# A change to a kernel

A Trainium2 kernel in raw Bass. Each change is traced through the code before it is run; then its result is given, and at the end why.

## The inputs

From the reference program:

~~~python
D_MODEL = 1024
BATCH = 1
SEQ = 2048
DEPTH = 2
GRID_W = 64
CTX_LEN = 256
HEAD_DIM = 64
N_Q_HEADS = 12
N_KV_HEADS = 4
Q_PER_KV = N_Q_HEADS // N_KV_HEADS
ATTN_W = N_Q_HEADS * HEAD_DIM
KV_W = N_KV_HEADS * HEAD_DIM
ROPE_THETA = 10000.0
ROPE_PAIRS = HEAD_DIM // 4
Q_BLOCK = 128
N_FGROUPS = 4
FGROUP_W = 64
FNET_W = N_FGROUPS * FGROUP_W
EVEN_MIX_W = ATTN_W + FNET_W
EVEN_IN_W = 2 * ATTN_W + 2 * KV_W + 2 * FNET_W
EVEN_SPLITS = [ATTN_W, 2 * ATTN_W, 2 * ATTN_W + KV_W, 2 * ATTN_W + 2 * KV_W, 2 * ATTN_W + 2 * KV_W + FNET_W]
MLSTM_HEADS = 4
MLSTM_HEAD_DIM = 256
MLSTM_W = MLSTM_HEADS * MLSTM_HEAD_DIM
CHUNK = 128
N_GATES = 4 * MLSTM_HEADS
ODD_IN_W = 5 * MLSTM_W + N_GATES
ODD_SPLITS = [MLSTM_W, 2 * MLSTM_W, 3 * MLSTM_W, 4 * MLSTM_W, 5 * MLSTM_W]
N_EVEN = (DEPTH + 1) // 2
N_ODD = DEPTH // 2
ALPHA = (2.0 * DEPTH) ** 0.25
BETA = (8.0 * DEPTH) ** -0.25
EPS = 1e-6
kernel_name = 'hybrid_gqa_fnet_mlstm_prefix_dit'
_drawn_inputs = setup_inputs
def setup_inputs(seed: int = 0) -> dict:
    key = jax.random.key(seed)
    ks = jax.random.split(key, 17)
    nrm = lambda k, shape, std: jax.random.normal(k, shape, jnp.float32) * std
    lin = jnp.linspace(3.0, 6.0, MLSTM_HEADS, dtype=jnp.float32)
    zer = jnp.zeros((MLSTM_HEADS,), jnp.float32)
    gate_base = jnp.concatenate([zer, lin, zer, lin])
    return {
        'x': nrm(ks[0], (BATCH, SEQ, D_MODEL), 1.0),
        'c': nrm(ks[1], (BATCH, D_MODEL), 1.0),
        'ctx': nrm(ks[2], (BATCH, CTX_LEN, D_MODEL), 1.0),
        'c_ctx': nrm(ks[3], (D_MODEL,), 1.0),
        'ada_w': nrm(ks[4], (DEPTH, D_MODEL, 3 * D_MODEL), 0.5 * D_MODEL ** -0.5),
        'ada_b': nrm(ks[5], (DEPTH, 3 * D_MODEL), 0.02),
        'post_ln_gain': 1.0 + nrm(ks[6], (DEPTH, D_MODEL), 0.02),
        'post_ln_bias': nrm(ks[7], (DEPTH, D_MODEL), 0.02),
        'even_w_in': nrm(ks[8], (N_EVEN, D_MODEL, EVEN_IN_W), D_MODEL ** -0.5),
        'even_q_gain': 1.0 + nrm(ks[9], (N_EVEN, HEAD_DIM), 0.02),
        'even_k_gain': 1.0 + nrm(ks[10], (N_EVEN, HEAD_DIM), 0.02),
        'even_f_gain': 1.0 + nrm(ks[11], (N_EVEN, N_FGROUPS, FGROUP_W), 0.02),
        'even_w_fmix': nrm(ks[12], (N_EVEN, N_FGROUPS, FGROUP_W, FGROUP_W), FGROUP_W ** -0.5),
        'even_w_out': nrm(ks[13], (N_EVEN, EVEN_MIX_W, D_MODEL), BETA * EVEN_MIX_W ** -0.5),
        'odd_w_in': nrm(ks[14], (N_ODD, D_MODEL, ODD_IN_W), D_MODEL ** -0.5),
        'odd_gate_bias': gate_base + nrm(ks[15], (N_ODD, N_GATES), 0.1),
        'odd_w_out': nrm(ks[16], (N_ODD, MLSTM_W, D_MODEL), BETA * MLSTM_W ** -0.5),
    }
def setup_inputs(seed=0):
    import zlib
    import numpy as np
    out = dict(_drawn_inputs(seed))
    spreads = {}
    factors = {'even_q_gain': 8.0, 'even_k_gain': 8.0, 'even_f_gain': 21.807}
    for name, (base, spread) in spreads.items():
        noise = np.random.default_rng([zlib.crc32(name.encode()), seed]).standard_normal(out[name].shape)
        drawn = base * np.exp(spread * noise) if base else spread * noise
        out[name] = __import__('jax').numpy.asarray(drawn.astype(out[name].dtype))
    for name, factor in factors.items():
        out[name] = (out[name] * factor).astype(out[name].dtype)
    return out
~~~

## The kernel

This version passes the check below. Parts that the changes do not touch are left out, as marked.

~~~python
from contextlib import ExitStack
import numpy as np
import concourse.bass as bass
from concourse import mybir
F32 = mybir.dt.float32
F32R = mybir.dt.float32r
ALU = mybir.AluOpType
ACT = mybir.ActivationFunctionType
AX = mybir.AxisListType
P = 128
D = 1024
KD = D // P
# ... lines 13 to 15 left out
CT = CTX // P
# ... lines 17 to 20 left out
QPK = NQ // NKV
# ... lines 22 to 34 left out
class Memory:
# ... lines 36 to 39 left out
    def ps(self, name, shape=(P, 512)):
        return self.stack.enter_context(self.nc.psum_tensor(name, list(shape), F32))
    def sem(self, name, count=None):
        new = [self.nc.alloc_semaphore(name if count is None else f"{name}{i}") for i in range(count or 1)]
        self.sems += new
        return new[0] if count is None else new
# ... lines 46 to 56 left out
class Steps:
    def __init__(self, eng, sem, base=0):
        self.eng, self.sem, self.base, self.n = eng, sem, base, 0
# ... lines 60 to 62 left out
    def wait(self):
        self.eng.wait_ge(self.sem, self.base + self.n)
def modulation(nc, m, a, s, keep):
# ... lines 66 to 92 left out
    with nc.Block() as block:
# ... lines 94 to 105 left out
        def _(act):
            act.wait_ge(small, 64)
            nc.scalar.activation(sil[:], ct[:], ACT.Silu).then_inc(silu_done, 1)
            for n, (l, src, h) in enumerate(rows):
# ... lines 110 to 159 left out
def normalised(nc, m, layer, x_src, mod, h_hi, h_lo, first, count, ident):
# ... lines 161 to 174 left out
    hi_done, lo_done, ready = m.sem(tag + "hi", 2), m.sem(tag + "lo", 2), m.sem(tag + "ready")
    with nc.Block() as block:
# ... lines 177 to 183 left out
        def _(dve):
# ... lines 185 to 197 left out
            def modulate(n, p, v):
                dve.wait_ge(mcol_done, n + 1)
                dve.wait_ge(tr_done[p], v + 1)
                dve.wait_ge(lo_done[p], v)
# ... lines 202 to 217 left out
        def _(pool):
# ... lines 219 to 226 left out
            def low_part(n, p, v):
                pool.wait_ge(hi_done[p], v + 1)
                nc.gpsimd.tensor_tensor(h_lo[:, :, n, :], hf[:, p], h_hi[:, :, n, :].bitcast(F32), ALU.subtract).then_inc(lo_done[p], 1)
# ... lines 230 to 238 left out
        def _(act):
            act.wait_ge(ready, 1)
            nc.scalar.activation(warm[:], half[:], ACT.Identity).then_inc(warm_done, 1)
            with act.Fori(0, count // 2) as v:
                for p in range(2):
                    act.wait_ge(mcol_done, 2 * v + p + 1)
                    act.wait_ge(tr_done[p], v + 1)
                    act.wait_ge(lo_done[p], v)
                    for k in range(KD // 2, KD):
                        ins = nc.scalar.activation(hf[:, p, k, :], tp[p][:, k // 4, (k % 4) * P:(k % 4 + 1) * P],
                                                   ACT.Identity, bias=mcol[:, p, 0, k:k + 1], scale=mcol[:, p, 1, k:k + 1])
# ... lines 250 to 267 left out
def projected(nc, m, tag, w_src, out, h_hi, h_lo, wbuf, chunks, first, tiles, gates=None):
# ... lines 269 to 273 left out
    w_ld, hi_done, lo_done = m.sem(tag + "w_ld"), m.sem(tag + "w_hi"), m.sem(tag + "w_lo")
# ... lines 275 to 277 left out
    if gates is not None:
# ... lines 279 to 281 left out
        spans = [(t0, min(4, nt - t0)) for t0 in range(0, nt, 4)]
# ... lines 283 to 288 left out
    with nc.Block() as block:
# ... lines 290 to 300 left out
        def _(act):
# ... lines 302 to 304 left out
            def load(c, v, p):
                act.wait_ge(lo_done, c)
# ... lines 307 to 312 left out
        def _(pool):
            def split(c, v, p):
                pool.wait_ge(w_ld, 16 * c + 16)
                pool.wait_ge(hi_done, c + 1)
                nc.gpsimd.tensor_tensor(wlo[:, p], wst[:], whi[:, p].bitcast(F32), ALU.subtract).then_inc(lo_done, 1)
            over_chunks(pool, split)
        @block.vector
        def _(dve):
            if gates is not None:
# ... lines 322 to 325 left out
                for i, (t0, n) in enumerate(spans):
                    dve.wait_ge(g_mm, i + 1)
                    nc.vector.tensor_scalar(graw[:, (first + t0) * P:(first + t0 + n) * P], gacc[i % 2][:, 0:n * P], gbias[:], None, ALU.add).then_inc(g_out, 1)
# ... lines 329 to 339 left out
        def _(pe):
            if gates is not None:
                pe.wait_ge(g_split, 2)
                for i, (t0, n) in enumerate(spans):
                    if i >= 2:
                        pe.wait_ge(g_out, i - 1)
                    for k in range(KD):
                        mm = split_mm(nc, gacc[i % 2][:, 0:n * P], wg_hi[:, k, :], wg_lo[:, k, :],
                                      h_hi[:, k, t0:t0 + n, :].rearrange("p t n -> p (t n)"), h_lo[:, k, t0:t0 + n, :].rearrange("p t n -> p (t n)"),
                                      k == 0, k == KD - 1)
                    mm.then_inc(g_mm, 1)
            def products(c, v, p):
                pe.wait_ge(lo_done, c + 1)
# ... lines 353 to 359 left out
def projections(nc, m, a, s, keep, layer, graw):
    ncols = (W0_COLS, W1_COLS)[layer]
    x_src, w_src, out = ((a["x"], a["w0"], s["proj0"]), (s["x1"], a["w1"], s["proj1"]))[layer]
    for part, (first, count) in enumerate(PARTS):
# ... lines 364 to 386 left out
def wait(eng, sem, base, n):
    if not (isinstance(n, int) and n <= 0):
        eng.wait_ge(sem, base + n)
def heads(nc, m, a, s, keep, kres, vres):
# ... lines 391 to 411 left out
    hi_done, lo_done = m.sem("hd_hi_done"), m.sem("hd_lo_done")
# ... lines 413 to 415 left out
    with nc.Block() as block:
# ... lines 417 to 464 left out
                    nc.gpsimd.tensor_tensor(rs[:], ss[:], eps[:], ALU.add).then_inc(ready, 1)
                    pool.wait_ge(ready, n + 3)
                    nc.gpsimd.tensor_tensor(rs[:], rs[:], half[:], ALU.pow).then_inc(rs_done, 1)
                    pool.wait_ge(nrm_done, n + 1)
                    pool.wait_ge(rot_done, n)
                    for i in range(2):
                        nc.gpsimd.tensor_tensor(prod[:, 2 + i], nrm[:, :, 32:64], rope[:, p, 1 - i, :].unsqueeze(1).broadcast_to([P, NHD, 32]), ALU.mult).then_inc(prod_done, 1)
        @block.vector
        def _(dve):
            dve.wait_ge(const, 32)
            nc.vector.tensor_scalar(gq[:], gq[:], float(HD) ** 0.5, None, ALU.mult).then_inc(const, 1)
            nc.vector.tensor_scalar(gf[:], gf[:], float(HD) ** 0.5, None, ALU.mult).then_inc(const, 1)
            dve.wait_ge(const, 34)
            with dve.Fori(0, NT // 2) as v:
                for p in range(2):
                    n = 2 * v + p
                    K = 5
                    c = Steps(dve, chain, n * K)
                    dve.wait_ge(sq_done, n + 1)
                    nc.vector.tensor_reduce(ss[:], sq[:].rearrange("p (h d) -> p h d", d=HD), AX.X, ALU.add).then_inc(ss_done, 1)
                    dve.wait_ge(rs_done, n + 1)
                    dve.wait_ge(prod_done, 2 * n)
                    c.did(nc.vector.tensor_tensor(nrm[:], raw[:, p, 0:bq].rearrange("p (h d) -> p h d", d=HD), rs[:, 0:NHD].unsqueeze(2).broadcast_to([P, NHD, HD]), ALU.mult))
                    c.wait()
                    nc.vector.tensor_tensor(nrm[:], nrm[:], gq[:].rearrange("p (h d) -> p h d", d=HD), ALU.mult).then_inc(nrm_done, 1)
                    dve.wait_ge(un_stored[p], 16 * v)
                    c.did(nc.vector.tensor_tensor(un[:, p].rearrange("p (h d) -> p h d", d=HD), raw[:, p, C_U:C_GATE].rearrange("p (h d) -> p h d", d=HD),
                                                  rs[:, C_U // HD:].unsqueeze(2).broadcast_to([P, FW // HD, HD]), ALU.mult))
                    dve.wait_ge(nrm_done, n + 1)
                    for i in range(2):
                        c.did(nc.vector.tensor_tensor(prod[:, i], nrm[:, :, 0:32], rope[:, p, i, :].unsqueeze(1).broadcast_to([P, NHD, 32]), ALU.mult))
                    c.wait()
                    nc.vector.tensor_tensor(un[:, p], un[:, p], gf[:], ALU.mult).then_inc(un_done, 1)
                    dve.wait_ge(prod_done, 2 * n + 2)
                    c.did(nc.vector.tensor_tensor(rot[:, p, :, 0:32], prod[:, 0], prod[:, 2], ALU.subtract))
                    nc.vector.tensor_tensor(rot[:, p, :, 32:64], prod[:, 1], prod[:, 3], ALU.add).then_inc(rot_done, 1)
                    assert c.n == K
                    dve.wait_ge(hi_done, 3 * n + 1)
                    nc.vector.tensor_tensor(vres[:, n, :, HD:P], raw[:, p, C_V:C_U].rearrange("p (h d) -> p h d", d=HD), vres[:, n, :, 0:HD].bitcast(F32), ALU.subtract).then_inc(raw_used[p], 1)
                    dve.wait_ge(hi_done, 3 * n + 3)
                    dve.wait_ge(rot_done, n + 1)
                    nc.vector.tensor_tensor(parts[:, 0:NQ, HD:P], rot[:, p, 0:NQ, :], parts[:, 0:NQ, 0:HD].bitcast(F32), ALU.subtract).then_inc(lo_done, 1)
                    for i in range(2):
                        nc.vector.tensor_tensor(parts[:, NHD:, i * HD:(i + 1) * HD], rot[:, p, NQ:NHD, :], parts[:, NQ:NHD, 0:HD].bitcast(F32), ALU.subtract).then_inc(lo_done, 1)
                    for g in (1, 3):
                        dve.wait_ge(tr_done[g], n + 1)
                        src = tp[g][:].rearrange("p (h n) -> p h n", n=P)
                        dst = qt[:, p, 4 * g:4 * g + 4, :] if g < 3 else kres[:, 4 * (g - 3):4 * (g - 3) + 4, bass.ds(n * P, P)]
                        nc.vector.tensor_copy(dst, src).then_inc(tr_out[g], 1)
        @block.tensor
        def _(pe):
            with pe.Fori(0, NT // 2) as v:
                for p in range(2):
                    n = 2 * v + p
                    pe.wait_ge(lo_done, 3 * n + 3)
                    for g in range(NGR):
                        pe.wait_ge(tr_out[g], n)
                        for i in range(4):
                            tr = nc.tensor.transpose(tp[g][:, i * P:(i + 1) * P], parts[:, 4 * g + i, :].bitcast(F32), ident[:])
                        tr.then_inc(tr_done[g], 1)
def attention(nc, m, a, s, keep, kres, vres, tag, q0, nq, nk):
    groups = [(4 * b, min(4, nk - 4 * b)) for b in range((nk + 3) // 4)]
    G, M = len(groups), QPK * nq
    V = M // 2
    q = m.sb(tag + "q", [P, 2, P], F32R)
    e = m.sb(tag + "e", [P, 2, nk * P])
    e_hi = m.sb(tag + "e_hi", [P, nk, 2, P], F32R)
    e_lo = m.sb(tag + "e_lo", [P, nk, 2, P], F32R)
    vcur = m.sb(tag + "vcur", [P, nk, P], F32R)
    mx = m.sb(tag + "mx", [P, G + 1])
    nbias = m.sb(tag + "nbias", [P, 2])
    esum = m.sb(tag + "esum", [P, 2, G])
    tot = m.sb(tag + "tot", [P, 2])
    rden = m.sb(tag + "rden", [P, 2])
    ot = m.sb(tag + "ot", [P, 2, P])
    o = m.sb(tag + "o", [P, 2, HD])
    fold = m.sb(tag + "fold", [P, P])
    sc = [m.ps(tag + f"sc{b}") for b in range(G)]
    tp = [m.ps(tag + f"tp{i}") for i in range(2)]
    acc = m.ps(tag + "acc")
# ... lines 545 to 556 stand in the diff
            before(g)
            for p in range(2):
                body(g, p, p, 0)
            if V > 2:
                with eng.Fori(1, V - 1) as v:
                    for p in range(2):
                        body(g, 2 * v + p, p, v)
            for p in range(2):
                body(g, M - 2 + p, p, V - 1)
            after(g)
    none = lambda g: None
    fixed = lambda i: isinstance(i, int)
    is_last = lambda i: fixed(i) and i == M - 1
    in_first = lambda i: fixed(i) and i < 2
    with nc.Block() as block:
        @block.sync
        def _(sp):
            sp.dma_start(fold[:], a["fold"]).then_inc(fold_ld, 16)
            def load(g, i, p):
                sp.dma_start(q[:, p, :].bitcast(F32), s["q"][QPK * g + i // nq, i % nq + q0]).then_inc(q_ld[p], 16)
            def store(g, i, p):
                sp.wait_ge(o_done, g * M + i + 1)
                sp.dma_start(s["attn"][bass.ds((i % nq + q0) * P, P), bass.ds((QPK * g + i // nq) * HD, HD)], o[:, p, :]).then_inc(stored[p], 16)
            def before(g):
                for p in range(2):
                    load(g, p, p)
            def body(g, i, p, v):
                if not (fixed(i) and i >= M - 2):
                    sp.wait_ge(s_done, (g * M + i + 1) * G)
                    load(g, i + 2, p)
                if p == 1 and not in_first(i):
                    for k in range(2):
                        store(g, i - 3 + k, k)
            def after(g):
                for k in range(2):
                    store(g, M - 2 + k, k)
            over_heads(sp, before, body, after)
            for p in range(2):
                sp.wait_ge(stored[p], 16 * V * NKV)
        @block.scalar
        def _(act):
            def hi(g, i, p, v, b):
                t0, w = groups[b]
                act.wait_ge(t_done, (g * M + i) * G + b + 1)
                wait(act, pv_done, (g * V + v - 1) * G, b + 1 if not in_first(i) else 0)
                nc.scalar.activation(e_hi[:, t0:t0 + w, p, :], tp[(p * G + b) % 2][:, 0:w * P].rearrange("p (t n) -> p t n", n=P), ACT.Copy).then_inc(hi_done, 1)
            def out(g, v):
                act.wait_ge(pv_done, (g * V + v + 1) * G)
# ... lines 605 to 621 stand in the diff
            dve.wait_ge(fold_ld, 16)
            def maximum(g, i, b):
                dve.wait_ge(s_done, (g * M + i) * G + b + 1)
                nc.vector.reduce_max(mx[:, b:b + 1], sc[b][:, 0:groups[b][1] * P], AX.X).then_inc(mx_done, 1)
            def bias(g, i, p):
                n = (g * M + i) * (G + 1)
                dve.wait_ge(mx_done, n + G)
                nc.vector.reduce_max(mx[:, G:G + 1], mx[:, 0:G], AX.X).then_inc(mx_done, 1)
                dve.wait_ge(mx_done, n + G + 1)
                nc.vector.tensor_scalar(nbias[:, p:p + 1], mx[:, G:G + 1], -scale, None, ALU.mult).then_inc(bias_done, 1)
            def lo(g, i, p, b):
# ... lines 633 to 647 stand in the diff
            def before(g):
                nc.vector.tensor_copy(vcur[:], vres[:, 0:nk, g, :].bitcast(F32)).then_inc(v_done, 1)
                for b in range(G):
# ... lines 651 to 665 stand in the diff
            pe.wait_ge(fold_ld, 16)
            def scores(g, i, p, v, b):
                t0, w = groups[b]
                if b == 0:
                    pe.wait_ge(q_ld[p], 16 * (g * V + v + 1))
                wait(pe, e_done, (g * M + i - 1) * G, b + 1 if not (fixed(i) and i == 0) else 0)
                for k in range(2):
                    mm = nc.tensor.matmul(sc[b][:, 0:w * P], q[:, p, :], kres[:, g + NKV * k, t0 * P:(t0 + w) * P], start=(k == 0), stop=(k == 1))
                mm.then_inc(s_done, 1)
            def turned(g, i, p, b):
                t0, w = groups[b]
                pe.wait_ge(e_done, (g * M + i) * G + b + 1)
                wait(pe, lo_done, (g * M + i) * G - 1, b if not (fixed(i) and i * G + b < 2) else 0)
                for t in range(w):
                    mm = nc.tensor.transpose(tp[(p * G + b) % 2][:, t * P:(t + 1) * P], e[:, p, (t0 + t) * P:(t0 + t + 1) * P], keep["ident"][:])
                mm.then_inc(t_done, 1)
            def values(g, v, b):
                t0, w = groups[b]
                pe.wait_ge(lo_done, (g * M + 2 * v + 1) * G + b + 1)
                if b == 0:
                    pe.wait_ge(v_done, g + 1)
                    pe.wait_ge(o_done, g * M + 2 * v)
                for t in range(t0, t0 + w):
                    nc.tensor.matmul(acc[:, 0:2 * P], vcur[:, t, :], e_hi[:, t].rearrange("p a n -> p (a n)"), start=(t == 0), stop=False)
                    mm = nc.tensor.matmul(acc[:, 0:2 * P], vcur[:, t, :], e_lo[:, t].rearrange("p a n -> p (a n)"), start=False, stop=(t == nk - 1))
                mm.then_inc(pv_done, 1)
            def folded(g, v):
                pe.wait_ge(ot_done, g * V + v + 1)
                for p in range(2):
                    mm = nc.tensor.matmul(acc[:, (2 + p) * P:(3 + p) * P], ot[:, p, :], fold[:], start=True, stop=True)
                mm.then_inc(fold_done, 1)
            def before(g):
# ... lines 698 to 715 stand in the diff
def fourier(nc, m, a, s, keep):
    jobs = ((0, CT, "dft_ctx"), (CT, LT, "dft_lat"))
    H = LT // 2
    u = m.sb("fo_u", [P, NT, FW])
    ev, od = m.sb("fo_ev", [P, H - 1, FW]), m.sb("fo_od", [P, H - 1, FW])
    z = m.sb("fo_z", [P, H + 1 + 2, 3, FW])
    tabs = [m.sb("fo_" + name, [P, 2, R, P]) for _, R, name in jobs]
    head_tab, mix = m.sb("fo_head", [P, 2, P]), m.sb("fo_mix", [P, 2, P])
    g12 = m.sb("fo_g", [P, 2, 2, P])
    yt = m.sb("fo_yt", [P, 2, 4, P])
    o = m.sb("fo_o", [P, 2, FW])
    pg, py, po = m.ps("fo_pg"), [m.ps(f"fo_py{i}") for i in range(2)], [m.ps(f"fo_po{i}") for i in range(2)]
    ld, chain, z_done = m.sem("fo_ld"), m.sem("fo_chain"), m.sem("fo_z_done")
    g_mm, g_done = m.sem("fo_g_mm"), m.sem("fo_g_done")
    y_mm, y_out, o_mm, o_out, stored = m.sem("fo_y_mm"), m.sem("fo_y_out"), m.sem("fo_o_mm"), m.sem("fo_o_out"), m.sem("fo_stored", 2)
    outs = [(j, R, r, (H + 1 + r if j == 0 else min(r, R - r)), j == 1 and r > H) for j, (_, R, _) in enumerate(jobs) for r in range(R)]
    with nc.Block() as block:
        @block.sync
        def _(sp):
            sp.dma_start(head_tab[:], a["dft_head"].rearrange("c p n -> p c n")).then_inc(ld, 16)
            sp.dma_start(mix[:], a["fmix"].rearrange("c p n -> p c n")).then_inc(ld, 16)
            sp.dma_start(u[:], s["un"].rearrange("(t p) n -> p t n", p=P)).then_inc(ld, 16)
            for tab, (_, _, name) in zip(tabs, jobs):
                sp.dma_start(tab[:], a[name]).then_inc(ld, 16)
            for n, (j, R, r, _, _) in enumerate(outs):
                sp.wait_ge(o_out, n + 1)
                rows = s["four"][0:CTX] if j == 0 else s["four"][CTX:T]
                sp.dma_start(rows.rearrange("(m r) c -> r m c", r=R)[r], o[:, n % 2, :]).then_inc(stored[n % 2], 16)
            for i in range(2):
                sp.wait_ge(stored[i], 16 * (len(outs) // 2))
        @block.vector
        def _(dve):
            dve.wait_ge(ld, 80)
            c = Steps(dve, chain)
            c.did(nc.vector.tensor_tensor(z[:, H + 1, 0, :], u[:, 0], u[:, 1], ALU.add))
            c.did(nc.vector.tensor_tensor(z[:, H + 2, 0, :], u[:, 0], u[:, 1], ALU.subtract))
            x = u[:, CT:]
            c.did(nc.vector.tensor_tensor(ev[:], x[:, 1:H], x[:, LT - 1:H:-1], ALU.add))
            c.did(nc.vector.tensor_tensor(od[:], x[:, 1:H], x[:, LT - 1:H:-1], ALU.subtract))
            for r in range(H + 1):
                c.did(nc.vector.tensor_tensor(z[:, r, 0, :], x[:, 0], x[:, H], ALU.add if r % 2 == 0 else ALU.subtract))
            c.did(nc.vector.memset(z[:, 0:H + 1:H, 1:3, :], 0.0))
            for i in range(1, H):
                c.wait()
                for r in range(H + 1):
                    co = float(np.cos(2 * np.pi * ((i * r) % LT) / LT))
                    c.did(nc.vector.scalar_tensor_tensor(z[:, r, 0, :], ev[:, i - 1], co, z[:, r, 0, :], ALU.mult, ALU.add))
                for r in range(1, H):
                    si = -float(np.sin(2 * np.pi * ((i * r) % LT) / LT))
                    if i == 1:
                        c.did(nc.vector.tensor_scalar(z[:, r, 1, :], od[:, 0], si, None, ALU.mult))
                    else:
                        c.did(nc.vector.scalar_tensor_tensor(z[:, r, 1, :], od[:, i - 1], si, z[:, r, 1, :], ALU.mult, ALU.add))
            c.wait()
            nc.vector.tensor_scalar(z[:, 1:H, 2, :], z[:, 1:H, 1, :], -1.0, None, ALU.mult).then_inc(z_done, 1)
            for n in range(len(outs)):
                dve.wait_ge(o_mm, n + 1)
                if n >= 2:
                    dve.wait_ge(stored[n % 2], 16 * (n // 2))
                nc.vector.tensor_copy(o[:, n % 2, :], po[n % 2][:, 0:FW]).then_inc(o_out, 1)
        @block.scalar
        def _(act):
            act.wait_ge(g_mm, 1)
            nc.scalar.activation(g12[:], pg[:].rearrange("p (c h n) -> p c h n", c=2, h=2), ACT.Copy).then_inc(g_done, 1)
            for n in range(len(outs)):
                act.wait_ge(y_mm, n + 1)
                if n >= 2:
                    act.wait_ge(o_mm, n - 1)
                nc.scalar.activation(yt[:, n % 2], py[n % 2][:].rearrange("p (c n) -> p c n", c=4), ACT.Copy).then_inc(y_out, 1)
        @block.tensor
        def _(pe):
            pe.wait_ge(ld, 80)
            for c in range(2):
                for h in range(2):
                    mm = nc.tensor.matmul(pg[:, (2 * c + h) * P:(2 * c + h + 1) * P], head_tab[:, c, :], mix[:, h, :], start=True, stop=True)
            mm.then_inc(g_mm, 1)
            pe.wait_ge(z_done, 1)
            def mixed(n):
                pe.wait_ge(y_out, n + 1)
                if n == 0:
# ... lines 796 to 802 left out
            for n, (j, R, r, slot, conj) in enumerate(outs):
# ... lines 804 to 806 left out
                re, im, nim = (z[:, slot, i, :] for i in range(3))
                if conj:
                    im, nim = nim, im
                for h in range(2):
                    cols = slice(h * P, (h + 1) * P)
                    for c, terms in enumerate((((re, co), (im, si)), ((re, si), (nim, co)))):
# ... lines 813 to 815 left out
                        for i, (lhs, rhs) in enumerate(terms):
# ... lines 817 to 821 left out
def mixer_out(nc, m, a, s, keep, layer, out):
    L0 = layer == 0
    tag = f"mo{layer}_"
    t0 = 0 if L0 else CT
    N = NT - t0
# ... lines 827 to 845 left out
    sg_done, tr_done, hi_done, lo_done = m.sem(tag + "sg_done"), m.sem(tag + "tr"), m.sem(tag + "hi"), m.sem(tag + "lo")
# ... lines 847 to 850 left out
    def over_turns(eng, before, body, after=None):
# ... lines 852 to 861 left out
    def tile(fn, n, p, v, step):
        q = (p + step) % 2
        w = v + (p + step - q) // 2
        if not isinstance(n, int) or 0 <= n + step < N:
            fn(n + step, q, w)
    first = lambda n: isinstance(n, int) and n == 0
    with nc.Block() as block:
        @block.sync
        def _(sp):
# ... lines 871 to 874 left out
            def inputs(n, p, v):
                sp.wait_ge(y_done[p], v)
                rows = bass.ds((n + t0) * P, P)
# ... lines 878 to 885 left out
            def residual(n, p, v):
                sp.wait_ge(x_used[p], v)
                sp.dma_start(x[:, p, :], x_src[bass.ds((n + t0) * P, P), :]).then_inc(x_ld[p], 16)
# ... lines 889 to 900 left out
        def _(act):
            act.wait_ge(const, 16 * (4 if L0 else 3))
            fn = ACT.Silu if L0 else ACT.Sigmoid
            def gates(n, p, v):
# ... lines 905 to 907 left out
                nc.scalar.activation(sg[:], ins[:, p, NIN // 2:NIN, :], fn).then_inc(sg_done, 1)
# ... lines 909 to 953 left out
        def _(dve):
# ... lines 955 to 961 left out
            def post(n, p, v):
# ... lines 963 to 973 left out
                c.wait()
# ... lines 975 to 978 left out
                c.wait()
# ... lines 980 to 995 left out
            def low_part(n, p, v):
                dve.wait_ge(hi_done, n + 1)
                nc.vector.tensor_tensor(y_lo[:, p], tp[p][:].rearrange("p a (k n) -> p (a k) n", n=P), y_hi[:, p].bitcast(F32), ALU.subtract).then_inc(lo_done, 1)
# ... lines 999 to 1008 left out
        def _(pe):
            def products(n, p):
                if first(n):
                    pe.wait_ge(w_lo, 2)
                pe.wait_ge(lo_done, n + 1)
# ... lines 1014 to 1019 left out
            def turned(n, p, v):
                pe.wait_ge(y_done[p], v + 1)
                if not (isinstance(n, int) and n < 2):
                    pe.wait_ge(lo_done, n - 1)
                for k in range(KD):
                    tr = nc.tensor.transpose(tp[p][:, k // 4, (k % 4) * P:(k % 4 + 1) * P], y[:, p, k * P:(k + 1) * P], keep["ident"][:])
                tr.then_inc(tr_done, 1)
            def body(n, p, v):
                tile(turned, n, p, v, 1)
                products(n, p)
            over_turns(pe, lambda: turned(0, 0, 0), body)
    m.end()
def gate_rows(nc, m, a, keep, graw, mrow, cols, dec):
    R = NR
# ... lines 1034 to 1037 left out
    tot, amax, tot_t, amax_t, m_t, m_in_t, m_in, m_last = (small(n) for n in ("tot", "amax", "tot_t", "amax_t", "m_t", "m_in_t", "m_in", "m_last"))
# ... lines 1039 to 1046 left out
    blocks = [(i, t0, min(4, NT - t0)) for i in range(2) for t0 in range(0, NT, 4)]
    ch = lambda ap: ap.rearrange("p (c n) -> p c n", n=P)
    bc = lambda ap: ap.unsqueeze(2).broadcast_to([R, NT, P])
    with nc.Block() as block:
# ... lines 1051 to 1058 left out
        def _(act):
            nc.scalar.activation(tmp[:], graw[64:64 + R, :], ACT.Abs).then_inc(s_done, 1)
            act.wait_ge(s_done, 1)
            nc.scalar.activation(tmp[:], tmp[:], ACT.Exp, scale=-1.0).then_inc(s_done, 1)
            act.wait_ge(s_done, 2)
            nc.scalar.activation(tmp[:], tmp[:], ACT.Ln, bias=1.0).then_inc(s_done, 1)
            for n, (dst, sc) in enumerate(((arrs[0][64:64 + R, :], 1.0), (arrs[1][0:R, :], 1.0), (arrs[1][64:64 + R, :], -1.0), (decr[0:R, :], 1.0))):
                act.wait_ge(diff_done, n + 1)
                nc.scalar.activation(dst, dst, ACT.Exp, scale=sc).then_inc(s_done, 1)
        @block.vector
        def _(dve):
            c = Steps(dve, v_done)
            def do(ins):
                c.did(ins)
                c.wait()
# ... lines 1074 to 1088 left out
            for dst, src in ((tot, cum), (amax, cmax)):
                do(V.tensor_copy(dst[FW_, :], src[FW_, P - 1::P]))
                do(V.tensor_copy(dst[BW_, :], src[BW_, 0::P]))
            for dst, src in ((tot_t, tot), (amax_t, amax)):
# ... lines 1093 to 1111 left out
            for n, (i, t0, w) in enumerate(blocks):
                dve.wait_ge(tr_done, n + 1)
                src = tp[n % 2][:, 0:w * P].rearrange("p (t g r) -> p t g r", g=4, r=32)
                for t in range(w):
                    V.tensor_copy(cols[:, t0 + t, i], src[:, t, :, 0:MH]).then_inc(tr_out, 1)
# ... lines 1117 to 1119 left out
        def _(pe):
            out_n = 0
            for n, (i, t0, w) in enumerate(blocks):
                if n == 0:
                    pe.wait_ge(scaled, 1)
                if i == 1 and t0 == 0:
# ... lines 1126 to 1128 left out
                for t in range(w):
                    tr = nc.tensor.transpose(tp[n % 2][:, t * P:(t + 1) * P], arrs[i][:, (t0 + t) * P:(t0 + t + 1) * P], keep["ident"][:])
# ... lines 1131 to 1136 left out
def mlstm(nc, m, a, s, keep, mrow, cols, dec):
    VC = MD + 2
# ... lines 1139 to 1147 left out
    inter, total = m.sb("ml_inter", [P, 2, VC]), m.sb("ml_total", [P, 2, VC])
# ... lines 1149 to 1156 left out
    col_done, tr_done, tr_out, sc_mm, mx_mm = (m.sem("ml_" + x) for x in ("col", "tr", "tr_out", "sc", "mx"))
    dw_done, sw_done, in_mm, st_mm, up_mm, vw_done = (m.sem("ml_" + x) for x in ("dw", "sw", "in", "st", "up", "vw"))
    inter_done, total_done, den_done, h_done, up_half, up_done = (m.sem("ml_" + x) for x in ("inter", "total", "den", "h", "up_half", "up_done"))
# ... lines 1160 to 1165 left out
    with nc.Block() as block:
# ... lines 1167 to 1186 left out
        def _(pool):
            nc.gpsimd.memset(vb[:, :, :, :, MD:MD + 1], 1.0).then_inc(ready, 1)
            nc.gpsimd.memset(vb[:, :, :, :, MD + 1:VC], 0.0).then_inc(ready, 1)
            def weighted(u, base, ldv, cv):
# ... lines 1191 to 1193 left out
                wait(pool, up_mm, base, u - 1)
# ... lines 1195 to 1211 left out
        def _(act):
            with act.Fori(0, TURNS) as v:
# ... lines 1214 to 1218 left out
                def decays(u):
# ... lines 1220 to 1223 left out
                    nc.scalar.activation(dw[:, u % 2, :], pmx[:, 0:P], ACT.Exp, bias=ccol[:, p, d, 0, d, hh:hh + 1], scale=-1.0).then_inc(dw_done, 1)
                def from_state(u):
# ... lines 1226 to 1228 left out
                    nc.scalar.activation(inter[:, u % 2, :], pst[:, 0:VC], ACT.Copy, scale=ccol[:, p, d, 1, d, hh:hh + 1]).then_inc(inter_done, 1)
# ... lines 1230 to 1238 left out
        def _(dve):
# ... lines 1240 to 1245 left out
            def update(u, base, cv):
# ... lines 1247 to 1250 left out
                for k, sem in enumerate((up_half, up_done)):
# ... lines 1252 to 1257 left out
            with dve.Fori(0, TURNS) as v:
# ... lines 1259 to 1267 left out
                def outputs(u):
# ... lines 1269 to 1272 left out
                    V.tensor_tensor(total[:, u % 2, :], pin[:, 0:VC], inter[:, u % 2, :], ALU.add).then_inc(total_done, 1)
                    dve.wait_ge(total_done, b + u + 1)
                    c = Steps(dve, den_done, 3 * (b + u))
                    x = total[:, u % 2, MD:MD + 1]
                    c.did(V.scalar_tensor_tensor(den[:, 0:1], x, -1.0, x, ALU.mult, ALU.max))
                    c.wait()
                    c.did(V.tensor_tensor(den[:, 1:2], den[:, 0:1], ccol[:, p, d, 1, 2 + d, hh:hh + 1], ALU.max))
                    c.wait()
                    c.did(V.reciprocal(den[:, 2:3], den[:, 1:2]))
                    c.wait()
                    if hh == 0:
                        dve.wait_ge(stored[d][p], 16 * v)
                    V.tensor_scalar(h[:, d, p, hh * MD:(hh + 1) * MD], total[:, u % 2, 0:MD], den[:, 2:3], None, ALU.mult).then_inc(h_done, 1)
# ... lines 1286 to 1293 left out
        def _(pe):
# ... lines 1295 to 1305 left out
            with pe.Fori(0, TURNS) as v:
                b = NU * v
                def turned(u):
                    p, d, hh = U[u]
                    pe.wait_ge(ld[d][p], 48 * v + 80)
                    pe.wait_ge(tr_out, b + max(u - 1, 0))
                    for k, src in enumerate((qb, qb, kb, kb)):
                        x = nc.tensor.transpose(tp[u % 2][:, k * P:(k + 1) * P], src[:, d, p, hh * MD + (k % 2) * P:hh * MD + (k % 2 + 1) * P], keep["ident"][:])
                    x.then_inc(tr_done, 1)
# ... lines 1315 to 1334 left out
                turned(0)
                for u in range(NU):
                    if u + 1 < NU:
                        turned(u + 1)
# ... lines 1339 to 1373 left out
def tables():
    t = {"ident": np.eye(P)}
    t["fold"] = np.concatenate([np.concatenate([np.eye(HD)] * 2), np.zeros((P, P - HD))], 1)
# ... lines 1377 to 1385 left out
        R = length // P
# ... lines 1387 to 1400 left out
def program(nc, a, out):
    m = Memory(nc)
    dram = lambda name, shape: nc.dram_tensor(name, list(shape), F32, kind="Internal").ap()
# ... lines 1404 to 1461 left out
~~~

## The check

Each version is built for the chip and then run in the instruction-level simulator with its race detector on. The run must end, and the outputs must be finite and agree with the reference within bounds. A version can fail by a data race, a semaphore race, a deadlock, NaN or inf, wrong values, a read of memory that it has not written, or a refusal by the build. The simulator fills memory that was never written with NaN and refuses most reads of bytes that still belong to an earlier tile.

## Change 1, to the kernel above

~~~diff
--- before.py
+++ after.py
@@ -545,12 +545,21 @@
     fold_ld, v_done = m.sem(tag + "fold_ld"), m.sem(tag + "v")
     q_ld, s_done, mx_done, bias_done = m.sem(tag + "q_ld", 2), m.sem(tag + "s"), m.sem(tag + "mx"), m.sem(tag + "bias")
     e_done, t_done, hi_done, lo_done = m.sem(tag + "e"), m.sem(tag + "t"), m.sem(tag + "hi"), m.sem(tag + "lo")
-    pv_done, r_done, ot_done, fold_done = m.sem(tag + "pv"), m.sem(tag + "r"), m.sem(tag + "ot"), m.sem(tag + "fold")
+    pv_done, ot_done, fold_done = m.sem(tag + "pv"), m.sem(tag + "ot"), m.sem(tag + "fold")
+    tot_done, rden_done = m.sem(tag + "tot"), m.sem(tag + "rden")
     o_done, stored = m.sem(tag + "o"), m.sem(tag + "stored", 2)
     scale = HD ** -0.5
-    own = {b + 2: b for b in range(G - 2)}
-    later = {i: b for i, b in enumerate(range(max(G - 2, 0), G))}
-    OUT_AT, FOLD_AT, NORM_AT = min(2, G - 1), min(3, G - 1), G - 1
+    T_LAG, H_LAG, L_LAG = (1, 2, 2) if G > 2 else (0, 0, 0)
+    if G > 2:
+        OWN, BEFORE = {(1, G - 1): [0], (1, G): [1]}, {(0, 0): [2], (0, 2): [3], (0, G): list(range(4, G))}
+        OUT_AT, FOLD_AT, NORM_AT = (1, 0), (1, 1), (1, 2)
+    else:
+        OWN, BEFORE = {(1, G): list(range(G))}, {}
+        OUT_AT = FOLD_AT = NORM_AT = (0, 0)
+    def lagging(fn, lag, slot):
+        for b in range(G):
+            if min(b + lag, G) == slot:
+                fn(b)
     def over_heads(eng, before, body, after):
         with eng.Fori(0, NKV) as g:
             eng.wait_ge(o_done, g * M)
@@ -605,17 +614,17 @@
                 nc.scalar.activation(ot[:], acc[:, 0:2 * P].rearrange("p (t n) -> p t n", n=P), ACT.Copy).then_inc(ot_done, 1)
             def body(g, i, p, v):
                 act.wait_ge(bias_done, g * M + i + 1)
-                for b, (t0, w) in enumerate(groups):
-                    wait(act, t_done, (g * M + i - 2) * G, b + 1 if not in_first(i) else 0)
-                    if b == 0 and not in_first(i):
-                        act.wait_ge(r_done, 2 * (g * M + i - 1))
-                    nc.scalar.activation(e[:, p, t0 * P:(t0 + w) * P], sc[b][:, 0:w * P], ACT.Exp, bias=nbias[:, p:p + 1], scale=scale,
-                                         accum_out=esum[:, p, b:b + 1]).then_inc(e_done, 1)
-                    if b:
-                        hi(g, i, p, v, b - 1)
-                    if p == 0 and b == OUT_AT and not in_first(i):
+                for b in range(G + 1):
+                    if b < G:
+                        t0, w = groups[b]
+                        wait(act, t_done, (g * M + i - 2) * G, b + 1 if not in_first(i) else 0)
+                        if b == 0 and not in_first(i):
+                            act.wait_ge(tot_done, g * M + i - 1)
+                        nc.scalar.activation(e[:, p, t0 * P:(t0 + w) * P], sc[b][:, 0:w * P], ACT.Exp, bias=nbias[:, p:p + 1], scale=scale,
+                                             accum_out=esum[:, p, b:b + 1]).then_inc(e_done, 1)
+                    lagging(lambda k: hi(g, i, p, v, k), H_LAG, b)
+                    if (p, b) == OUT_AT and not in_first(i):
                         out(g, v - 1)
-                hi(g, i, p, v, G - 1)
             over_heads(act, none, body, lambda g: out(g, V - 1))
         @block.vector
         def _(dve):
@@ -633,15 +642,17 @@
                 t0, w = groups[b]
                 dve.wait_ge(hi_done, (g * M + i) * G + b + 1)
                 nc.vector.tensor_tensor(e_lo[:, t0:t0 + w, p, :], tp[(p * G + b) % 2][:, 0:w * P].rearrange("p (t n) -> p t n", n=P), e_hi[:, t0:t0 + w, p, :].bitcast(F32), ALU.subtract).then_inc(lo_done, 1)
-            def denominator(g, i, p):
-                n = 2 * (g * M + i)
+            def total(g, i, p):
                 dve.wait_ge(e_done, (g * M + i + 1) * G)
-                nc.vector.reduce_sum(tot[:, p:p + 1], esum[:, p, :], AX.X).then_inc(r_done, 1)
-                dve.wait_ge(r_done, n + 1)
-                nc.vector.reciprocal(rden[:, p:p + 1], tot[:, p:p + 1]).then_inc(r_done, 1)
+                if p == 0 and not in_first(i):
+                    dve.wait_ge(rden_done, g * V + i // 2)
+                nc.vector.reduce_sum(tot[:, p:p + 1], esum[:, p, :], AX.X).then_inc(tot_done, 1)
+            def reciprocals(g, v):
+                dve.wait_ge(tot_done, g * M + 2 * v + 2)
+                nc.vector.reciprocal(rden[:], tot[:]).then_inc(rden_done, 1)
             def norm(g, v):
                 dve.wait_ge(fold_done, g * V + v + 1)
-                dve.wait_ge(r_done, 2 * (g * M + 2 * v + 2))
+                dve.wait_ge(rden_done, g * V + v + 1)
                 for p in range(2):
                     dve.wait_ge(stored[p], 16 * (g * V + v))
                     nc.vector.tensor_scalar(o[:, p, :], acc[:, (2 + p) * P:(2 + p) * P + HD], rden[:, p:p + 1], None, ALU.mult).then_inc(o_done, 1)
@@ -651,15 +662,17 @@
                     maximum(g, 0, b)
                 bias(g, 0, 0)
             def body(g, i, p, v):
-                for b in range(G):
-                    if not is_last(i):
+                for b in range(G + 1):
+                    if b < G and not is_last(i):
                         maximum(g, i + 1, b)
                         if b == G - 1:
                             bias(g, i + 1, 1 - p)
-                    lo(g, i, p, b)
-                    if p == 0 and b == NORM_AT and not in_first(i):
+                    lagging(lambda k: lo(g, i, p, k), L_LAG, b)
+                    if (p, b) == NORM_AT and not in_first(i):
                         norm(g, v - 1)
-                denominator(g, i, p)
+                total(g, i, p)
+                if p == 1:
+                    reciprocals(g, v)
             over_heads(dve, before, body, lambda g: norm(g, V - 1))
         @block.tensor
         def _(pe):
@@ -698,18 +711,19 @@
                 for b in range(G):
                     scores(g, 0, 0, 0, b)
             def body(g, i, p, v):
-                for b in range(G):
-                    if not is_last(i):
+                for b in range(G + 1):
+                    if b < G and not is_last(i):
                         scores(g, i + 1, 1 - p, v + p, b)
-                    if p == 1 and b in own:
-                        values(g, v, own[b])
-                    if p == 0 and b in later and not in_first(i):
-                        values(g, v - 1, later[b])
-                    turned(g, i, p, b)
-                    if p == 0 and b == FOLD_AT and not in_first(i):
-                        folded(g, v - 1)
+                    lagging(lambda k: turned(g, i, p, k), T_LAG, b)
+                    for k in OWN.get((p, b), ()):
+                        values(g, v, k)
+                    if not in_first(i):
+                        for k in BEFORE.get((p, b), ()):
+                            values(g, v - 1, k)
+                        if (p, b) == FOLD_AT:
+                            folded(g, v - 1)
             def after(g):
-                for b in later.values():
+                for b in (k for ks in BEFORE.values() for k in ks):
                     values(g, V - 1, b)
                 folded(g, V - 1)
             over_heads(pe, before, body, after)
~~~

### Trace

1. The diff, hunk by hunk.
 - Semaphores: `r_done` is replaced by `tot_done` and `rden_done`. `own`/`later` become the lags `T_LAG, H_LAG, L_LAG`, the tables `OWN`/`BEFORE`, pairs `(p, slot)` and `lagging`.
 - ACT body: slots 0..G. It touches `e`, `e_hi`, `esum`, `sc`, `tp`, and `out` moves to (1,0).
 - DVE: `denominator` is split into `total` (`tot[:, p]`) and `reciprocals` (`rden[:]`, [P,2]). `norm` waits on `rden_done`.
 - DVE body: `lo` lags by 2 slots and `norm` moves to (1,2).
 - PE body: `turned` lags by 1. `values` and `folded` follow the tables.

2. Slots for the latent call. The call lines are left out. With CTX_LEN 256 and SEQ 2048 there are 18 tiles, so nk=18 gives G=5 and M=48, V=24 for nq=16. Five `sc`, two `tp` and one `acc` make 8 banks, as before. `turned` runs b=0..4 in slots 1..5. `hi` and `lo` run b=0,1,2 in slots 2,3,4 and b=3,4 both in slot 5. `BEFORE` is {(0,0):[2], (0,2):[3], (0,5):[4]} and `OWN` is {(1,4):[0], (1,5):[1]}.

3. Do the denominators stay ordered? `total(i)` brings `tot_done` to gM+i+1. Exp (i,0) waits for gM+i-1, which is total(i-2), the last reader of that `esum` half. `total(2v)` waits for `rden_done` gV+v, which is reciprocals(v-1). `reciprocals(v)` waits for gM+2v+2, both halves. `norm(v-1)` waits for gV+v. At i=46 the fixed value is 23, matching 23 earlier pairs. All these counts agree.

4. Can `reciprocals(v)` overwrite `rden` before `norm(v-1)` has read it? `values(v,0)` at PE (1,4) waits for `o_done` gM+2v. `turned(2v+1,4)` follows it on PE, `hi(2v+1,4)` waits for that transpose, and `lo(2v+1,4)` precedes `reciprocals` on DVE. That chain closes it.

5. `acc`. `values(v-1,4)` ends at (0,5) and `out(v-1)` waits for pv_done (gV+v)·5. `folded(v-1)` at (1,1) waits for `ot_done`, `norm(v-1)` at (1,2) waits for `fold_done`, and `values(v,0)` at (1,4) waits for `o_done`. By the Trainium skill's PSUM page a start clears the whole bank's written-bits for its quadrants. No accumulation group is open when `folded` starts, so nothing is lost.

6. Deadlock, tried on a middle trip. `turned(i,2)` in slot 3 needs lo(i,0), in DVE slot 2 after maximum(i+1,2), whose scores are in PE slot 2. `turned(i,4)` in slot 5 needs lo(i,2), DVE slot 4, after scores(i+1,4) in PE slot 4. `hi(2v,4)` needs values(v-1,4), which stands in PE slot 5 after `turned(2v,4)` and needs only lo(2v-1,4). SP issues load(i+2) before its stores block on `o_done`. No cycle appears.

7. `tp` reuse. The bank is `(p * G + b) % 2`: over i=0 it is 0,1,0,1,0 and over i=1 it is 1,0,1,0,1. Transpose (i,b) therefore overwrites the bank of the one two places earlier. For b=0 that is (i-1,3), whose last reader is `lo(i-1,3)` on DVE. The wait is `wait(pe, lo_done, (g * M + i) * G - 1, b if not (...) else 0)`.
 - For b=1 it is count iG, hence lo(i-1,4).
 - For b=2 it is iG+1, hence lo(i,0).
 - For b=0 the argument n is the integer 0, and the helper reads `if not (isinstance(n, int) and n <= 0)`. No wait is issued for b=0 at any i.

8. What ordered b=0 before the change? DVE body i-1 ran max(i,3), lo(i-1,3), then max(i,4) and bias(i). The queue is strict FIFO, so `bias_done` for i came after lo(i-1,3). Exp (i,0) waits for `bias_done`, and `turned(i,0)` waits for `e_done` of (i,0). The missing wait was covered indirectly.

9. And after it? DVE body i-1 has max(i,4) and bias(i) in slot 4, followed by lo(i-1,2). Slot 5 then holds lo(i-1,3) and lo(i-1,4). So `bias_done` for i precedes lo(i-1,3), and the indirect cover is gone. Concretely, with g=0 and i=1: transposes (1,0) write `tp[1]`. lo(0,3) reads `tp[1]`, since (0+3)%2=1.

10. Does another wait on PE cover it?
 - `turned(0,4)` waits for lo_done 3, which is lo(0,2). lo(0,3) would need 4.
 - scores(2,0) and scores(2,1) wait for e_done 6 and 7. Those exps wait for bias_done 2, set before lo(0,3).
 - `hi(0,3)` and `hi(0,4)` precede those exps on ACT, but they are ACT's own reads. hi(0,4) waits for t_done 5, which leads back to lo(0,2).
 - For later i, exp (i,0) waits for total(i-2), not total(i-1). `total(i-1)` would have covered it.
 - For even i=2v, `values(v-1,2)` at (0,0) waits for lo(2v-1,2) only. `values(v-1,3)`, which waits for lo(2v-1,3), is in slot 2, after `turned(2v,0)` in slot 1.
 - q loads for scores(i+1) depend on scores(i-1) and on stores of older pairs.
 Nothing reaches lo(i-1,3).

11. Could timing hide it? After hi(i-1,3), ACT still runs hi(i-1,4) and exp (i,0) before the transpose may start. DVE can often finish lo(i-1,3) meanwhile, but no semaphore says so. The PSUM page also names a PE write beside a VectorE read of one bank and quadrant as a collision.

12. Small call, G=1. All lags are 0. DVE slot 0 does max, bias(i+1), lo(i,0). `turned(i,0)` needs lo(i-2,0), which still precedes bias(i). `values(v,0)` at (1,1), then `folded`, `out` and `norm` at (0,0) of the next pair, keep the old relations.

13. Weighing. The denominators, `acc`, `e_hi` and `e` are ordered, and no deadlock was found. The unordered pair is the PE transposes `turned(i,0)` into `tp[(p*G)%2]` and the DVE read `lo(i-1,3)` of the same bank, from i=1 of the G=5 call on every trip. Values would often come out right, so the race detector is expected to report first: a data race on `tp`.

Verdict before the run: it fails with a data race (chance of passing: 8 in 100).

### Result

The version failed with a data race.

~~~text
PsumBankConflict: PSUM bank conflict (core 0): PE WRITE(al_tp1) and the earlier DVE READ(al_tp1) both use PSUM bank 6, partitions 0-31, and nothing orders them: the earlier instruction is DVE instruction #723 and engine PE is only synchronized with DVE instructions through #722.
Prior Instruction I-5050 : DVE TensorTensor wait:S[al_hi]>=R[DVE_tmp_4991] out=[dt.float32r@al_e_lo_set+3072:[[4608, 128], [256, 4], [1, 128]]] in=[dt.float32@al_tp1_set:[[512, 128], [1, 512]], dt.float32@al_e_hi_set+3072:[[4608, 128], [256, 4], [1, 128]]] op=AluOpType.subtract  update:S[al_lo]++1
Current Instruction I-5524 :  PE Matmult wait:S[al_e]>=R[PE_tmp_5513] out=[dt.float32@al_tp1_set:[[512, 128], [1, 128]]] in=[dt.float32@keep_ident_set:[[128, 128], [1, 128]], dt.float32@al_e_set+2304:[[4608, 128], [1, 128]]] start_tensor_calc=True stop_tensor_calc=True is_transpose=True tile_size=(128, 128) tile_position=(0, 0) 
~~~

## Trying a fix

Steps 7 to 10 found it: PE's I-5524 is transpose (1,0) into `al_tp1`, with `e` offset 2304; DVE's I-5050 is lo(0,3), with `e_lo` offset 3072. For b=0, `turned` must wait for lo_done `(g * M + i) * G - 1`, which `wait` drops because n is 0.

~~~diff
--- before.py
+++ after.py
@@ -689,5 +689,5 @@
                 t0, w = groups[b]
                 pe.wait_ge(e_done, (g * M + i) * G + b + 1)
-                wait(pe, lo_done, (g * M + i) * G - 1, b if not (fixed(i) and i * G + b < 2) else 0)
+                wait(pe, lo_done, (g * M + i) * G - 2, b + 1 if not (fixed(i) and i * G + b < 2) else 0)
                 for t in range(w):
                     mm = nc.tensor.transpose(tp[(p * G + b) % 2][:, t * P:(t + 1) * P], e[:, p, (t0 + t) * P:(t0 + t + 1) * P], keep["ident"][:])
~~~

The counts for b of 1 and more stay as they were, and b=0 now waits for lo(i-1,3), or lo(i-2,0) when G is 1. That `lo` needs only transposes and `values` that PE issues earlier, so no cycle should arise. The skipped first transposes of a head stay covered by the `o_done` wait in `over_heads`. The remaining risk is a second fault hidden behind this one; recounting `rden`, `esum`, `acc` and `e_hi` shows none. Chance of passing: 88 in 100.

The patched version passed the check.

The pass confirms that the new wait orders the reported pair and that no fault hidden behind it fails the check; it was not run on a chip. The patch cures the fault and gives up only the overlap of `lo(i-1,3)` with `turned(i,0)` and with what PE queues behind it. The message fixes p and b of both instructions; i=1 and i=0 come from step 9. One correction: "needs only transposes and `values`" omits work queued earlier on DVE, such as `maximum`, which needs scores from PE, and `norm`, which needs `folded` and the `stored` count.

## Why change 1 failed

The Trainium skill's PSUM page gives the rule that decides the case: a TensorE write and a VectorE read of one bank and quadrant must not overlap. Before the change, DVE queue order with `bias_done` stood in for the wait that n=0 drops.

On a chip an overlap raises `PSUM_COLLISION` and corrupts reads, and a transpose landing early replaces transposed exponentials not yet read. Whether timing hides it there is not run.

The trace in hindsight. The forecast before the first run was right, and steps 7 to 10 decided it. The result also confirms nk=18, assumed in step 2 from left-out call lines (row 4608 = 18·256), and fits step 2's bank count: five `sc` and one `tp` come before bank 6. It does not show nq=16, so M=48, V=24 and the i=46 of step 3 still rest on those lines. Step 12 rests on an unprinted small call. The patched version keeps the rest of this schedule, so the absence of deadlock in step 6 and the orders in steps 3 to 5 stand in the simulator.

To carry over. When a change delays a consumer by some slots, check each reuse of a buffer it reads that has no wait of its own, here because the helper drops a zero count: find the indirect chain that protected it and see whether the delayed instruction still precedes that chain's signal.
